# A change to a kernel

A Trainium2 kernel in Tile. Each change is traced through the code before it is run; then its result is given, and at the end why.

## The inputs

From the reference program:

~~~python
D_MODEL = 1024
BATCH = 1
SEQ = 256
DEPTH = 2
D_NSA = 512
D_LRU = 512
D_CONV = 512
D_MIX = D_NSA + D_LRU + D_CONV
HEAD_DIM = 64
N_HEADS = D_NSA // HEAD_DIM
N_KV = 2
N_REP = N_HEADS // N_KV
KV_W = N_KV * HEAD_DIM
L_CMP = 32
S_CMP = 16
CMP_HIDDEN = 256
L_SLC = 64
K_SEL = 16
WINDOW = 512
Q_BLOCK = 128
N_BRANCH = 3
ROPE_THETA = 10000.0
LRU_BLOCKS = 8
LRU_BLOCK_W = D_LRU // LRU_BLOCKS
LRU_CONV = 4
LRU_C = 8.0
CONV_K = 31
EPS = 1e-6
NEG = -1e30
FORCE = 1e4
COL_SIZES = (D_NSA, KV_W, KV_W, KV_W, KV_W, KV_W, KV_W, N_HEADS * N_BRANCH,
             D_NSA, D_LRU, D_LRU, D_CONV, D_CONV, D_CONV)
N_IN = D_NSA * 2 + KV_W * 6 + N_HEADS * N_BRANCH + D_LRU * 2 + D_CONV * 3
DEPTH_2 = 1
GRID_W = 64
CTX_LEN = 256
N_MOD = 6
MLA_HEADS = 4
MLA_Q_RANK = 256
MLA_KV_RANK = 128
MLA_NOPE = 128
MLA_ROPE = 64
MLA_V = 128
MLA_QK = MLA_NOPE + MLA_ROPE
ROPE_AXIS = MLA_ROPE // 2
ROPE_BASE = 10000.0
ML_HEADS = 4
ML_QK = 64
ML_V = 128
ML_CHUNK = 64
CONV_W = 3
PEER_HEADS = 8
def setup_inputs(seed=0):
    out = dict(first_inputs(seed))
    for name, value in second_inputs(seed + 1).items():
        if name != "x":
            out[name + "_2"] = value
    return out
def setup_inputs(seed=0):
    import zlib
    import numpy as np
    out = dict(_drawn_inputs(seed))
    spreads = {}
    factors = {'norm_g': 3.872,
     'b_gate': 8.0,
     'cmp_pos': 8.0,
     'lru_b_a': 8.0,
     'lru_b_i': 8.0,
     'conv_dw_b': 3.957,
     'conv_ln_g': 6.725,
     'conv_ln_b': 7.409,
     'final_g': 2.676,
     'b_ada_2': 5.685,
     'g_norm1_2': 8.0,
     'g_cq_2': 8.0,
     'g_ckv_2': 8.0,
     'g_qn_2': 8.0,
     'g_kn_2': 8.0,
     'b_igate_2': 64.0,
     'g_mlstm_2': 64.0,
     'g_norm2_2': 29.051}
    for name, (base, spread) in spreads.items():
        noise = np.random.default_rng([zlib.crc32(name.encode()), seed]).standard_normal(out[name].shape)
        drawn = base * np.exp(spread * noise) if base else spread * noise
        out[name] = __import__('jax').numpy.asarray(drawn.astype(out[name].dtype))
    for name, factor in factors.items():
        out[name] = (out[name] * factor).astype(out[name].dtype)
    return out
~~~

## The kernel

This version passes the check below. Parts that the changes do not touch are left out, as marked.

~~~python
import numpy as np
import concourse.bacc as bacc
import concourse.bass as bass
import concourse.tile as tile
from concourse import mybir
from concourse.bass_utils import run_bass_kernel_spmd
F32 = mybir.dt.float32
F32R = mybir.dt.float32r
BF = mybir.dt.bfloat16
F16 = mybir.dt.float16
I32 = mybir.dt.int32
U32 = mybir.dt.uint32
AF = mybir.ActivationFunctionType
ALU = mybir.AluOpType
AX = mybir.AxisListType
PSUM = bass.MemoryType.PSUM
T = 256
D = 1024
EPS = 1e-6
NEG = -1e30
MAGIC = 1597463007.0
QC, KCC, VCC, KSC, VSC, KWC, VWC, GC, ZNC, UC, ZLC, GAC, GBC, ZCC = (
# ... lines 23 to 37 left out
CN = {}
_o = 0
for _n, _w in (("ident", 128), ("ones", 128), ("cmask", 128), ("rmask", 128), ("perm1", 128), ("perm2", 128),
               ("ltri", 128), ("utri", 128), ("iota", 128), ("cos2", 256), ("sin2", 256), ("bd4", 4),
               ("id32", 32), ("cmpm", 32), ("cmpv", 2), ("invf", 1), ("sel0", 1), ("sel1", 1), ("half", 2)):
    CN[_n] = (_o, _o + _w)
    _o += _w
NCN = _o
def _ktile(w, n):
    k, m = w.shape
    return w.reshape(k // 128, 128, m // n, n).transpose(2, 1, 0, 3)
def _pk(w):
    return w.reshape(w.shape[0] // 128, 128, w.shape[1]).transpose(1, 0, 2)
def _vec(v):
    return v.reshape(-1, 128).T
def constants():
    c = np.zeros((128, NCN), np.float32)
    def put(name, v):
        a, b = CN[name]
        c[:, a:b] = v
    p = np.arange(128)
    put("ident", np.eye(128))
    put("ones", 1.0)
    put("cmask", np.where(p[None, :] > p[:, None], NEG, 0.0))
    put("rmask", np.where(p[None, :] < p[:, None], NEG, 0.0))
    def perm(blk):
        m = np.zeros((128, 128))
        half = blk // 2
        for b in range(0, 128, blk):
            for i in range(half):
                m[b + half + i, b + i] = -1.0
                m[b + i, b + half + i] = 1.0
        return m
# ... lines 71 to 88 left out
        tt = b * 128 + p
# ... lines 90 to 96 left out
HP = [g * 4 + j for j in range(4) for g in range(2)]
def pack(inp):
# ... lines 99 to 137 left out
    def put(l, name, v):
        a, b = PB1[name]
        pb[l, :, a:b] = v
# ... lines 141 to 154 left out
    def put2(name, v):
        a, b = PB2[name]
        pb2[:, a:b] = v
# ... lines 158 to 161 left out
    put2("gckv", _vec(f["g_ckv_2"][0]))
    for nm, src in (("gq", "g_qn_2"), ("gk", "g_kn_2")):
        g = f[src][0]
        put2(nm + "n", g[:128, None])
        put2(nm + "r", np.concatenate([g[128:], g[128:]])[:, None])
# ... lines 167 to 197 left out
P = dict(np=5, glu=14, kv=35, kk=40, q=41, cmp=46, cmpd=5, w1n=62, cv0=32, cvd=35, att=57, attd=5, mix=137, woa=131, ln=145, pw2=160, wob=138, mod=5, ll=25000, sl=6000, nm=3, mt=(62, 80, 170, 243, 270), sp=29, L0=10, L1=196, S=369, B=504, u0=10, cx=125, h1=2, h2=6, X=16, lri=37, lnk=7, tp=2, tq=0, ta=0, ml=40, mld=2.6, rt=36, g0=-32, ga=104, gb=161, gc=157)
ORDER = [",0,C1c,E2,,3s,B,,DF,Aw,x,,y,zp,q,,,", "C,0,c1,2F3w,,D,E,sB,,,,Ax,y,z,p,q,,"]
PATTERN = "mmcmcccmmmcccmmcmaaaa"
def program(tc, A, dbg=lambda *a: None, stop=99):
# ... lines 202 to 204 left out
    def at(us):
        tc.cur_priority = 1000 + int(us * 1000)
    def mk(p, shape, dt=F32, tag=None, bufs=None):
        cnt[0] += 1
        kw = {} if bufs is None else {"bufs": bufs}
        return p.tile(list(shape), dt, name=f"{tag}_{cnt[0]}", tag=tag, **kw)
    def mm(out, lhsT, rhs, start, stop):
        return pe.matmul(out, lhsT, rhs, start=start, stop=stop)
    def tr(out, in_, ident):
        pe.transpose(out, in_, ident)
    def stt(out, a, s, b, op0, op1, e=None):
        return (e or dve).scalar_tensor_tensor(out, a, s, b, op0=op0, op1=op1)
    def ts(out, a, s1, s2, op0, op1=ALU.bypass, e=None):
        return (e or dve).tensor_scalar(out, a, s1, s2, op0=op0, op1=op1)
    def tt(out, a, b, op, e=None):
        return (e or dve).tensor_tensor(out, a, b, op=op)
    mul, add, sub = ALU.mult, ALU.add, ALU.subtract
    at(0)
    cp = tc.alloc_tile_pool(name="cp", bufs=1)
    wp = tc.alloc_tile_pool(name="wp", bufs=1)
    XT = mk(cp, [128, 8, T], tag="XT")
# ... lines 226 to 229 left out
    def C(name):
        a, b = CN[name]
        return cst[:, a:b]
    ident, ones = C("ident"), C("ones")
# ... lines 234 to 239 left out
    def P1(l, name):
        a, b = PB1[name]
        return pb1[l][:, a:b]
    def P2(name):
        a, b = PB2[name]
        return pb2[:, a:b]
# ... lines 246 to 249 left out
    LOAD_LEAD, SPLIT_LEAD = P["ll"], P["sl"]
    NRAW, NSP, NWA, NWM = 5, 3, 2, 2
    def wload(src, shape, tag="w", bufs=NRAW, pl=wp):
        p = tc.cur_priority
        tc.cur_priority = max(p - LOAD_LEAD, 2000)
        w = mk(pl, shape, tag=tag, bufs=bufs)
        nc.sync.dma_start(w, src)
        tc.cur_priority = p
        return w
    def wsplit(src, shape, tag="w"):
        w = wload(src, shape, tag)
        p = tc.cur_priority
        tc.cur_priority = max(p - SPLIT_LEAD, 0)
        hi = mk(wp, shape, F32R, tag=tag + "h", bufs=NSP)
        act.activation(hi, w, AF.Copy)
        lo = mk(wp, shape, F32R, tag=tag + "l", bufs=NSP)
        if first_splits:
            with tc.issue_after(first_splits.pop()):
                ins = tt(lo, w, hi.bitcast(F32), sub)
        else:
            ins = tt(lo, w, hi.bitcast(F32), sub)
        tc.cur_priority = p
        if taps:
            behind(ins.ins, P["tp"] if p < 1000 * P["L1"] else P["tq"])
        return hi, lo
    first_splits = []
    taps = []
    def behind(ins, n):
        p = tc.cur_priority
        tc.cur_priority = p + 100000
        with tc.issue_after(ins):
            for _ in range(int(n)):
                if taps:
                    taps.pop(0)()
        tc.cur_priority = p
    def mm3(out, pairs, first=True, last=True, late=False):
        n = len(pairs)
        for i, (ah, al, bh, bl) in enumerate(pairs):
            mm(out, ah, bh, first and i == 0, False)
            if late:
                mm(out, al, bh, False, False)
            else:
                mm(out, ah, bl, False, False)
                mm(out, al, bh, False, last and i == n - 1)
        if late:
            for i, (ah, al, bh, bl) in enumerate(pairs):
                mm(out, ah, bl, False, last and i == n - 1)
    def rsqrt(p, v, shape, tag, bufs=2):
# ... lines 298 to 303 left out
        for _ in range(3):
# ... lines 305 to 312 left out
    ps = tc.alloc_tile_pool(name="ps", bufs=2, space=PSUM)
    PB = dict(acc=2, acx=1, s=2, t=1, o=1, c=1)
    turn = [0, 0]
    def psum(tag, shape):
        if tag == "acc":
            turn[1] = (turn[1] + 1) % 3
            tag = "acx" if turn[1] == 0 else "acc"
        return mk(ps, shape, tag=tag, bufs=PB[tag])
    def tpsum(shape):
        turn[0] ^= 1
        return psum("to"[turn[0]], shape)
# ... lines 324 to 326 left out
        acc = psum("s", [128, T])
# ... lines 328 to 343 left out
    def token_sums(p, srcs, scales=None):
        r, c = total(p, srcs, True, scales)
        acc = psum("s", [128, 2])
        for b in range(2):
            mm(acc[:, b:b + 1], r[:, b * 128:b * 128 + 128], ones[0:c, 0:1], True, True)
        return acc
    scaled = []
    def spread(p, y):
        bc = psum("t", [128, T])
        for b in range(2):
            dg = mk(p, [128, 128], tag="dg", bufs=2)
            ts(dg, ident, y[:, b:b + 1], None, mul)
            mm(bc[:, b * 128:b * 128 + 128], ones, dg, True, True)
        return bc
    def norm_rstd(p, srcs, dim, eps=EPS):
        return rstd(p, token_sums(p, srcs), dim, eps)
    def rstd(p, acc, dim, eps=EPS):
        v = mk(p, [128, 2], tag="nv", bufs=2)
        ts(v, acc, 1.0 / (32 * dim), eps, mul, add)
        return spread(p, rsqrt(p, v, [128, 2], "n"))
    hh = mk(cp, [128, 8, T], F32R, tag="hh")
    hl = mk(cp, [128, 8, T], F32R, tag="hl")
    def norm_apply(p, src, gain, shift=None, hi=None, lo=None, bc=None):
        if bc is None:
            bc = norm_rstd(p, [src[:, k] for k in range(8)], D)
# ... lines 369 to 391 left out
    b1 = tc.alloc_tile_pool(name="b1", bufs=1)
    lo64, hi64, full = slice(0, 64), slice(64, 128), slice(0, 128)
    def slot(tag, n, dt=F32, bufs=1):
        return mk(b1, [128, SLOTS[tag]], dt, tag=tag, bufs=bufs)[:, 0:n]
    SLOTS = dict(g1=2048, g2=2048, g3=2048, g4=2048, g5=2048, g6=2048, gz4=1024, cz=1024, lu=2180, cs=512, silc=258,
# ... lines 397 to 420 left out
    def tables():
# ... lines 422 to 427 left out
        BIG = 12582912.0
        HALFPI = 1.5707963267948966
        PI_IN = 3.1415925
# ... lines 431 to 448 left out
        act.activation(ab, ab, AF.Ln, bias=1.0)
# ... lines 450 to 465 left out
    def layer(l, L, hook=lambda n: None):
        at(L)
        last = norm_apply(b1, XT, P1(l, "ng"))
# ... lines 469 to 474 left out
        def proj2(i, t=None):
            acc = psum("acc", [128, 2, T])
            for q in range(2):
                if t is not None:
                    at(L + t + 2.6 * q)
                wh, wl = wsplit(A["w1"][l, i + q], [128, 8, 128])
                mm3(acc[:, q], [(wh[:, k], wl[:, k], hh[:, k], hl[:, k]) for k in range(8)], late=i == 0)
            if t is not None:
                at(L + t + 5.2)
            return acc
        def rope(acc, n, outs):
            u = mk(b1, [128, 2, T], tag="tmp2", bufs=2)
            act.activation(u[:, 0:n], acc[:, 0:n], AF.Copy)
            rot = psum("s", [128, 2, T])
            mm(rot[:, 0:n], C("perm1"), u[:, 0:n], True, True)
            t2 = mk(b1, [128, 2, T], tag="tmp2b", bufs=2)
            tt(t2[:, 0:n], rot[:, 0:n], sinT[:, None, :].broadcast_to([128, n, T]), mul)
            tt(u[:, 0:n], u[:, 0:n], cosT[:, None, :].broadcast_to([128, n, T]), mul)
            for dst, sl in outs:
                tt(dst, u[sl, 0:n], t2[sl, 0:n], add)
# ... lines 495 to 514 left out
        for a, src in ((0, kcr[:, 0]), (1, kv[:, 1])):
# ... lines 516 to 565 left out
        def lru_in(i, t):
            u = proj2(8 + i, t)
            act.activation(ul[:, i:i + 2, 3:], u, AF.Copy)
# ... lines 569 to 607 left out
        def lru_gates(i):
            act.activation(xc[:, i], ul[:, i, 0:T], AF.Identity, scale=lcw[:, i * 4:i * 4 + 1], bias=lcb[:, i:i + 1])
            for j in range(1, 4):
                stt(xc[:, i], ul[:, i, j:j + T], lcw[:, i * 4 + j:i * 4 + j + 1], xc[:, i], mul, add)
            rp = psum("s", [128, 2, T])
            for w in range(2):
                mm(rp[:, w], wai[:, w, i], xc[:, i], True, True)
            act.activation(tha[:, i], rp[:, 0], AF.Tanh, scale=0.5, bias=hba[l][:, i:i + 1])
            act.activation(thi[:, i], rp[:, 1], AF.Tanh, scale=0.5, bias=hbi[l][:, i:i + 1])
# ... lines 617 to 633 left out
        def zpair(i):
            acc = proj2(20 + i)
            th = mk(b1, [128, 2, T], tag="tmp2", bufs=2)
            act.activation(th, acc, AF.Tanh, scale=0.5)
            stt(gz[:, i:i + 2] if i < 8 else gzc[:, i - 8:i - 6], th, 1.0, acc, add, mul)
# ... lines 639 to 645 left out
            def weights(bi, hs):
                w = mk(b1, [128, 8], tag="gsb", bufs=3)[:, hs]
                dve.reciprocal(w, sums[:, bi, hs])
                tt(w, w, gate[b][:, bi, hs], mul)
                return w
# ... lines 651 to 714 left out
        def pick(i):
            return (hh, hl, i) if i < 8 else (mch, mcl, i - 8)
        def msplit(i, src):
            h, lo, j = pick(i)
            act.activation(h[:, j:j + 2], src, AF.Copy)
            tt(lo[:, j:j + 2], src, h[:, j:j + 2].bitcast(F32), sub)
# ... lines 721 to 739 left out
        def conv_proj(n, pw):
            acc = psum("acc", [128, 2, T])
            for q in range(2):
                for k in range(4):
                    mm(acc[:, q], pw[k // 2][:, k % 2, (n + q) * 128:(n + q + 1) * 128], cv[:, k], k == 0, k == 3)
            stt(gzc[:, n:n + 2], acc, 0.5, gzc[:, n:n + 2], mul, mul)
            msplit(8 + n, gzc[:, n:n + 2])
# ... lines 747 to 749 left out
        def load_pw():
            pw.extend(wload(A["pw2"][l, :, k:k + 2], [128, 2, 512], "wa", NWA, b1) for k in (0, 2))
# ... lines 752 to 794 left out
    modt = mk(cp, [128, 48, 2], tag="modt")
    sc0 = mk(cp, [128, 8], tag="sc0")
    mg = {}
# ... lines 798 to 801 left out
        def prep():
            nc.sync.dma_start(pb2, A["pb2"])
            cT = P2("c").rearrange("p (k w) -> p k w", w=2)
            pool.memset(sc, 0.0)
            s2 = sc[:, :, 0:2]
            act.activation(s2, cT, AF.Tanh, scale=0.5)
            stt(s2, s2, 1.0, cT, add, mul)
            ts(s2, s2, 0.5, None, mul)
            act.activation(sc0, sc[:, :, 0], AF.Copy)
# ... lines 811 to 833 left out
    def modsum(acc, m, k):
        w = wload(A["wada"][m, k], [128, 4, 256]).rearrange("p j c -> p (j c)")
        s = sc0[:, k:k + 1]
        if k == 0 and m != 5:
            ts(acc, w, s, None, mul)
        else:
            stt(acc, w, s, acc, mul, add)
# ... lines 841 to 856 left out
    def second(C0, S):
# ... lines 858 to 860 left out
        CX = slot("g1", 2048).rearrange("p (k t) -> p k t", k=8)
# ... lines 862 to 864 left out
        H = [(chh, chl), (hh, hl)]
# ... lines 866 to 874 left out
        def proj(w, tiles, t):
            acc = psum("acc", [128, 2, T])
            h, lo = H[w]
            for q, i in enumerate(tiles):
                at(t + 2.6 * q)
                wh, wl = wsplit(A["w2t"][i], [128, 8, 128])
                mm3(acc[:, q], [(wh[:, k], wl[:, k], h[:, k], lo[:, k]) for k in range(8)], late=w == 1 and i < 2)
            at(t + 2.6 * len(tiles))
            return acc
        def natural(name, w, t):
            accs = [psum("acc", [128, 512]) for _ in range(2)]
            h, lo = H[w]
            for i, k0 in enumerate(range(0, 8, 2)):
                at(t + 2.6 * i)
                wh, wl = wsplit(A[name][:, k0:k0 + 2], [128, 2, 512])
                for b in range(2):
                    bs = slice(b * 128, b * 128 + 128)
                    mm3(accs[b], [(h[:, k, bs], lo[:, k, bs], wh[:, k - k0], wl[:, k - k0]) for k in (k0, k0 + 1)],
                        k0 == 0, k0 == 6)
            return accs
        yield
        GT = mk(b1, [128, 4, 16], tag="GT")
# ... lines 897 to 907 left out
        def conv3(acc, i, outs):
            u = cu[ci[0] % 3]
            ci[0] += 1
            act.activation(u[:, 1:T + 1], acc, AF.Copy)
            y = mk(b1, [128, T], tag="tmp", bufs=3)
            act.activation(y, u[:, 0:T], AF.Copy, scale=cqk[:, 3 * i:3 * i + 1])
            for j in (1, 2):
                stt(y, u[:, j:j + T], cqk[:, 3 * i + j:3 * i + j + 1], y, mul, add)
            th = mk(b1, [128, T], tag="tmp", bufs=3)
            act.activation(th, y, AF.Tanh, scale=0.5)
            for dst, sl in outs:
                stt(dst, th[sl], 1.0, y[sl], add, mul)
        def gates(w, acc):
            gt = slot("hidr", T)[0:16]
            act.copy(gt, acc[64:80])
            gp = psum("t", [128, 2, 16])
            for b in range(2):
                tr(gp[:, b], gt[:, b * 128:b * 128 + 128], ident[0:16, 0:16])
            tt(GT[:, 2 * w:2 * w + 2], gp, bif[:, None, :].broadcast_to([128, 2, 16]), add)
        def kvr(w, t):
            acc = proj(w, (2, 7), t)
            act.activation(ckv[:, w], acc[:, 0], AF.Copy)
            gates(w, acc[:, 1])
            act.activation(skr[0:64, w], acc[0:64, 1], AF.Square)
            for sl in (lo64, hi64):
                act.activation(krr[sl, w], acc[0:64, 1], AF.Copy, scale=P2("gkr")[lo64])
        def keys(w, t):
            acc = proj(w, (5, 6), t)
            for r in range(2):
                conv3(acc[:, r], 2 + r, [(km[:, r, w], full)])
        def values(w, t):
            for b, acc in enumerate(natural("w2v", w, t)):
                act.activation(va[:, w * 2 + b, :, 0:128], acc.rearrange("p (h v) -> p h v", v=128), AF.Copy)
# ... lines 941 to 946 left out
        acc = psum("s", [128, T])
# ... lines 948 to 955 left out
        acc = psum("s", [128, 2, 2])
# ... lines 957 to 968 left out
        bc = spread(b1, y1)
# ... lines 970 to 979 left out
        X = S + P["X"]
# ... lines 981 to 983 left out
        def rope2(u, dst):
            rot = psum("s", [128, T])
            mm(rot, C("perm2"), u, True, True)
            t1 = mk(b1, [128, T], tag="tmp", bufs=3)
            tt(t1, u, C("cos2"), mul)
            t2 = mk(b1, [128, T], tag="tmp", bufs=3)
            tt(t2, rot, C("sin2"), mul)
            tt(dst, t1, t2, add)
# ... lines 992 to 996 left out
        act.activation(lf, lf, AF.Ln, bias=1.0)
# ... lines 998 to 1001 left out
        before = {0: (((1, 2, 3), (0, 1, 2)), ((2, 3), (0, 1)), ((3,), (0,))),
                  1: (((0, 2), (1, 3)), ((3,), (0,)), ((2, 3), (0, 1)), ((2,), (1,)))}
        def tiles(v, ix, dl):
            return v[:, ix[0]:ix[-1] + 1:(ix[1] - ix[0] if len(ix) > 1 else 1), dl]
# ... lines 1006 to 1047 left out
        bc = norm_rstd(b1, [cq[:, k] for k in range(2)], 256)
# ... lines 1049 to 1082 left out
        act.activation(u, accr, AF.Copy, scale=P2("gqr"))
# ... lines 1084 to 1111 left out
        for b, acc in enumerate(natural("w2o", 1, X + 31)):
# ... lines 1113 to 1130 left out
        for q in range(4):
            tr(rp[:, q * 128:q * 128 + 128], rk[:, q * 4:q * 4 + 4], ident)
        rkh, rkl = slot("blk", 512, F32R)[0:4], slot("cw2", 512, F32R)[0:4]
        act.activation(rkh, rp, AF.Copy)
        tt(rkl, rp, rkh.bitcast(F32), sub)
        for h in range(4):
            bc = psum("s", [128, 512])
            one = id8[0:4, h:h + 1].broadcast_to([4, 128])
            mm(bc, one, rkh, True, False)
            mm(bc, one, rkl, False, True)
            tt(kn[:, h], kn[:, h], bc, mul)
            hs = (lo64, hi64)[h % 2]
            tt(krz[hs, h], krf[hs], bc[hs], mul)
        pTs = slot("wa", 1024, bufs=NWA).rearrange("p (k t) -> p k t", k=4)
        def mla():
            for h in range(4):
                for b in range(2):
                    bs = slice(b * 128, b * 128 + 128)
                    s = psum("s", [128, 512])
                    mm(s, qn[:, h, bs], kn[:, h], True, False)
                    mm(s, qr[:, h // 2, bs], krz[:, h], False, True)
                    mx = mk(b1, [128, 2], tag="mmx", bufs=4)
                    dve.tensor_reduce(mx[:, 0:1], s, axis=AX.X, op=ALU.max)
                    rqc = rq[:, b * 4 + h:b * 4 + h + 1]
                    stt(mx[:, 1:2], mx[:, 0:1], -1.0, rqc, mul, mul)
                    pr = slot(("blk", "cw2")[b], 512)
                    sm = mk(b1, [128, 1], tag="msm", bufs=4)
                    act.activation(pr, s, AF.Exp, bias=mx[:, 1:2], scale=rqc, accum_out=sm)
                    dve.reciprocal(sm, sm)
                    ts(pr, pr, sm, None, mul)
                    pT = tpsum([128, 4, 128])
                    for kt in range(4):
                        tr(pT[:, kt], pr[:, kt * 128:(kt + 1) * 128], ident)
                    act.activation(pTs[:, :, bs], pT, AF.Copy)
                    yield
                o = psum("acc", [128, T])
                for kt in range(4):
                    mm(o, vml[:, kt, h * 128:(h + 1) * 128], pTs[:, kt], kt == 0, kt == 3)
                act.activation(chh[:, h], o, AF.Copy)
                tt(chl[:, h], o, chh[:, h].bitcast(F32), sub)
        hs = [slot(t, 512).rearrange("p (h v) -> p h v", h=4) for t in ("vsw", "kv")]
        def finish(r):
            ss = mk(b1, [128, 2, 2], tag="ss", bufs=2)
            for b in range(2):
                for e in range(2):
                    junk = mk(b1, [128, 128], tag="dg", bufs=2)
                    act.activation(junk, hs[b][:, 2 * r + e], AF.Square, accum_out=ss[:, b, e:e + 1])
            ss = ss.rearrange("p b e -> p (b e)")
            ts(ss, ss, 1.0 / 128, EPS, mul, add)
            y = rsqrt(b1, ss, [128, 4], "rl", 2)
            ts(y, y, 0.5, None, mul)
            rs = slice(2 * r, 2 * r + 2)
            for b in range(2):
                bs = slice(b * 128, b * 128 + 128)
                hv = hs[b][:, rs]
                tt(hv, hv, y[:, 2 * b:2 * b + 2, None].broadcast_to([128, 2, 128]), mul)
                hf = hv.rearrange("p h v -> p (h v)")
                tt(hf, hf, so[b][:, 256 * r:256 * r + 256], mul)
                tp = tpsum([128, 2, 128])
                for h in range(2):
                    tr(tp[:, h], hv[:, h], ident)
                act.activation(chh[:, 4 + 2 * r:6 + 2 * r, bs], tp, AF.Copy)
                tt(chl[:, 4 + 2 * r:6 + 2 * r, bs], tp, chh[:, 4 + 2 * r:6 + 2 * r, bs].bitcast(F32), sub)
        def cells():
            for r in range(2):
                qk = mk(cp, [128, 4, 2, T], tag=("hh", "hl")[r])
                for q in range(4):
                    acc = psum("acc", [128, 2, T])
# ... lines 1199 to 1201 left out
                for d in range(2):
                    W = []
                    g6 = slot("g6", 2048).rearrange("p (e q t c) -> p e q t c", e=2, q=4, t=2) if d else None
                    for e in range(2):
# ... lines 1206 to 1213 left out
                        E = g6[:, e] if d else slot("wm", 1024, bufs=NWM).rearrange("p (q t c) -> p q t c", q=4, t=2)
                        for q in range(2):
                            act.activation(E[:, q], mb[:, :, 0], AF.Exp, scale=-1.0, bias=av[:, q, dh:dh + 1])
                        if d == 0:
                            spec = ((2, slice(0, 2), m4[:, 1:3]), (3, slice(1, 2), m4[:, 3:4]))
                        else:
                            spec = ((2, slice(0, 1), m4[:, 1:2]), (3, slice(0, 2), m4[:, 0::3]))
                        for q, sl, src in spec:
                            act.activation(E[:, q, sl], src, AF.Exp, scale=-1.0, bias=av[:, q, dh:dh + 1])
                        q4 = qk[:, :, e].rearrange("p q (t c) -> p q t c", c=128)
                        tt(E[:, 0:2], E[:, 0:2], q4[:, 0:2], mul)
                        for q, sl, src in spec:
                            tt(E[:, q, sl], E[:, q, sl], q4[:, q, sl], mul)
                        W.append(E)
# ... lines 1228 to 1245 left out
                finish(r)
        gt1 = modt[:, 16:24, 0]
        def project(j):
            for n2 in range(4):
                wh, wl = wsplit(A["wo2"][j, n2], [128, 4, 256])
                acc = psum("acc", [128, 2, T])
                for q in range(2):
                    s = slice(q * 128, q * 128 + 128)
                    mm3(acc[:, q], [(wh[:, k, s], wl[:, k, s], chh[:, 4 * j + k], chl[:, 4 * j + k]) for k in range(4)])
                    n = n2 * 2 + q
                    stt(XT[:, n], acc[:, q], gt1[:, n:n + 1], XT[:, n], mul, add)
                yield
        steps = dict(m=mla(), c=cells(), a=project(0), x=modparts())
        n = 0
        for c in PATTERN:
# ... lines 1261 to 1263 left out
        for c in "mcxa":
            for _ in steps[c]:
                pass
        dbg("mix", chh.bitcast(F32))
        at(X + 93)
# ... lines 1269 to 1274 left out
        for q in range(2):
            for k in range(8):
                mm(bp[:, q:q + 1], w0[q][:, k], modt[:, 24 + k, 0:1], k == 0, k == 7)
        b0 = mk(b1, [128, 2], tag="nv4")
        act.activation(b0, bp, AF.Copy)
# ... lines 1280 to 1284 left out
        for q in range(2):
            act.activation(w0h[:, q], w0[q], AF.Copy)
            tt(w0l[:, q], w0[q], w0h[:, q].bitcast(F32), sub)
        xh = slot("g1", 2048, F32R).rearrange("p (k t) -> p k t", k=8)
        xl = slot("g5", 2048, F32R).rearrange("p (k t) -> p k t", k=8)
        at(X + 100)
        for n, _ in enumerate(project(1)):
            at(X + 101.5 + 2.6 * n)
            for k in (2 * n, 2 * n + 1):
                gk = mg["pr"][:, k:k + 1]
                act.activation(xh[:, k], XT[:, k], AF.Copy, scale=gk)
                stt(xl[:, k], XT[:, k], gk, xh[:, k].bitcast(F32), mul, sub)
            at(X + 100 + 2.6 * (n + 1))
        dbg("x2", XT)
        at(X + 111)
        ssum = token_sums(b1, [XT[:, k] for k in range(8)])
        v = mk(b1, [128, 2], tag="nv", bufs=2)
        ts(v, ssum, 1.0 / (32 * D), EPS, mul, add)
# ... lines 1303 to 1315 left out
        for b in range(2):
            for q in range(2):
                mm(sp[:, b, q], qs[:, q, b * 128:b * 128 + 128], sk0[:, q], True, True)
            stt(sca0[:, b], sp[:, b], y[:, b:b + 1], kb, mul, add)
        hh = mk(cp, [128, 8, T], F32R, tag="hh")
        hl = mk(cp, [128, 8, T], F32R, tag="hl")
        act.activation(rs2, y, AF.Copy)
        b1.release()
    def peer(B):
        pp = tc.alloc_tile_pool(name="pp", bufs=1, reuse_waits="tile")
        def pst(tag, shape):
            if tag == "v":
                turn[1] = (turn[1] + 1) % 4
                tag = ("acx", "c", "o", "t")[turn[1]]
            else:
                tag = dict(u="acc", g="s")[tag]
            return mk(ps, shape, tag=tag, bufs=PB[tag])
        at(B - 20)
        sk = mk(pp, [128, 16, 128], tag="sk")
        nc.sync.dma_start(sk, A["subk"])
        identr = mk(pp, [128, 128], F32R, tag="identr")
        act.activation(identr, ident, AF.Copy)
        hn = [mk(pp, [128, D], tag=f"hn{b}") for b in range(2)]
        eix = [mk(pp, [128, 8, 16], U32, tag=f"eix{b}") for b in range(2)]
        gat = [mk(pp, [128, 8, 16], tag=f"gat{b}") for b in range(2)]
        sca = mk(pp, [128, 7, 2, 2, 128], tag="sca")
        def scores(h, t):
            acc = pst("u", [128, 2, T])
            for q in range(2):
                at(t + 2.6 * q)
                wh, wl = wsplit(A["wpq"][2 * h + q], [128, 8, 128])
                mm3(acc[:, q], [(wh[:, k], wl[:, k], hh[:, k], hl[:, k]) for k in range(8)])
            at(t + 5.2)
            qs = mk(pp, [128, 2, T], tag="qs", bufs=2)
            act.activation(qs, acc, AF.Copy)
            sp = pst("g", [128, 2, 2, 128])
            for b in range(2):
                for q in range(2):
                    mm(sp[:, b, q], qs[:, q, b * 128:b * 128 + 128], sk[:, 2 * h + q], True, True)
            act.activation(sca[:, h - 1], sp, AF.Copy)
        def normed():
            bc = psum("t", [128, T])
            for b in range(2):
                dg = mk(pp, [128, 128], tag="dg", bufs=3)
                ts(dg, ident, rs2[:, b:b + 1], None, mul)
                mm(bc[:, b * 128:b * 128 + 128], ones, dg, True, True)
            t = mk(pp, [128, 2 * D], tag="G", bufs=NG).rearrange("p (k t) -> p k t", k=8)
            for k in range(8):
                stt(t[:, k], XT[:, k], mg["pr"][:, k:k + 1], bc, mul, mul)
                sh = modt[:, 24 + k, 0:1]
                act.activation(hh[:, k], t[:, k], AF.Identity, bias=sh)
            for k in range(8):
                stt(hl[:, k], t[:, k], modt[:, 24 + k, 0:1], hh[:, k].bitcast(F32), add, sub)
        def natural():
            for b in range(2):
                for d in range(2):
                    acc = pst("u", [128, 4, 128])
                    for k in range(4):
                        for i, x in enumerate((hh, hl)):
                            last = mm(acc[:, k], x[:, d * 4 + k, b * 128:b * 128 + 128], identr, i == 0, i == 1)
                    act.activation(hn[b][:, d * 512:d * 512 + 512], acc.rearrange("p a b -> p (a b)"), AF.Copy)
            return last
        def subscores(h, b, p):
            return sca0[:, b, p] if h == 0 else sca[:, h - 1, b, p]
        def decode(pos, si, n, c, out):
            pi = mk(pp, [128, 2, 16], U32, tag="pi", bufs=2)[:, :, 0:n]
            yield ts(pi[:, 0], pos, c.bit_length() - 1, None, ALU.logical_shift_right)
            yield ts(pi[:, 1], pos, c - 1, None, ALU.bitwise_and)
            pf = mk(pp, [128, 2, 16], tag="pf", bufs=2)[:, :, 0:n]
            yield dve.tensor_copy(pf, pi)
            sif = mk(pp, [128, 2, 16], tag="sif", bufs=2)[:, :, 0:c]
            yield dve.tensor_copy(sif, si[:, :, 0:c])
            oh = mk(pp, [128, 512], tag="oh", bufs=1)[:, 0:2 * n * c].rearrange("p (w k c) -> p w k c", w=2, k=n)
            io = C("iota")[:, None, 0:c].broadcast_to([128, n, c])
            if n == 16:
                yield tt(oh.rearrange("p w k c -> p (w k) c"), C("iota")[:, None, 0:c].broadcast_to([128, 2 * n, c]),
                         pf.rearrange("p w k -> p (w k)")[:, :, None].broadcast_to([128, 2 * n, c]), ALU.is_equal)
            else:
                for w in range(2):
                    yield tt(oh[:, w], io, pf[:, w, :, None].broadcast_to([128, n, c]), ALU.is_equal)
            for w in range(2):
                yield tt(oh[:, w], oh[:, w], sif[:, w, None, :].broadcast_to([128, n, c]), mul)
            ij = mk(pp, [128, 2, 16], tag="ij", bufs=2)[:, :, 0:n]
            if n == 16:
                yield dve.tensor_reduce(ij.rearrange("p w k -> p (w k)"), oh.rearrange("p w k c -> p (w k) c"),
                                        axis=AX.X, op=add)
            else:
                for w in range(2):
                    yield dve.tensor_reduce(ij[:, w], oh[:, w], axis=AX.X, op=add)
            yield stt(out, ij[:, 0], 128.0, ij[:, 1], mul, add)
        def routing(h, b):
            def top16(v, ix, src, n, part=(0, 1)):
                if 0 in part:
                    yield dve.max(v[:, 0:8], src)
                    yield dve.max_index(ix[:, 0:8], v[:, 0:8], src)
                if 1 in part:
                    w = mk(pp, [128, n], tag="tmp", bufs=2)
                    yield dve.match_replace(w, v[:, 0:8], src, -3e38)
                    yield dve.max(v[:, 8:16], w)
                    yield dve.max_index(ix[:, 8:16], v[:, 8:16], w)
            first = h == 0 and b == 0
            sv = mk(pp, [128, 2, 16], tag="sv", bufs=2)
            si = mk(pp, [128, 2, 16], U32, tag="si", bufs=2)
            best = mk(pp, [128, 16], tag="best", bufs=2)
            pos = mk(pp, [128, 16], U32, tag="pos", bufs=2)
            e = eix[b][:, h]
            for p in range(2):
                yield from top16(sv[:, p], si[:, p], subscores(h, b, p), 128, (0,) if first else (0, 1))
            if first:
                c8 = mk(pp, [128, 8, 8], tag="c8")
                yield tt(c8, sv[:, 0, 0:8, None].broadcast_to([128, 8, 8]),
                         sv[:, 1, None, 0:8].broadcast_to([128, 8, 8]), add)
                yield from top16(best, pos, c8.rearrange("p a b -> p (a b)"), 64, (0,))
                yield from decode(pos[:, 0:8], si, 8, 8, e[:, 0:8])
                yield None
                for p in range(2):
                    yield from top16(sv[:, p], si[:, p], subscores(h, b, p), 128, (1,))
            cand = mk(pp, [128, 16, 16], tag="cand", bufs=1)
            yield tt(cand, sv[:, 0, :, None].broadcast_to([128, 16, 16]),
                     sv[:, 1, None, :].broadcast_to([128, 16, 16]), add)
            yield from top16(best, pos, cand.rearrange("p a b -> p (a b)"), 256, (1,) if first else (0, 1))
            if first:
                yield from decode(pos[:, 8:16], si, 8, 16, e[:, 8:16])
            else:
                yield from decode(pos, si, 16, 16, e)
            g = gat[b][:, h]
            yield ts(g, best, best[:, 0:1], None, sub)
            sm = mk(pp, [128, 1], tag="sm", bufs=2)
            act.activation(g, g, AF.Exp, accum_out=sm)
            yield dve.reciprocal(sm, sm)
            yield ts(g, g, sm, None, mul)
        xn = XT.rearrange("p k t -> p (k t)").rearrange("p (b d) -> p b d", b=2)
        def residual(held):
            xp = [pst("v", [128, 4, 128]) for _ in range(4)]
            for b in range(2):
                for k in range(8):
                    with tc.issue_after(held.ins):
                        tr(xp[b * 2 + k // 4][:, k % 4], XT[:, k, b * 128:b * 128 + 128], ident)
            for i in range(4):
                act.activation(xn[:, i // 2, (i % 2) * 512:(i % 2) * 512 + 512],
                               xp[i].rearrange("p a b -> p (a b)"), AF.Copy)
        vacc = []
        side = []
        def experts(h, b, t, nside, chunks):
            if not vacc:
                vacc.extend(pst("v", [128, 512]) for _ in range(4))
            c = 0
            for n in chunks:
                s = mk(pp, [128, 4], tag="s", bufs=3)
                rows = []
                for j in range(n):
                    k = c + j
                    at(t + PICK * k)
                    G = mk(pp, [128, 2 * D], tag="G", bufs=NG)
                    pool.indirect_dma_start(out=G, out_offset=None, in_=A["uv"],
                                            in_offset=bass.IndirectOffsetOnAxis(ap=eix[b][:, h, k:k + 1], axis=0))
                    at(t + PICK * k + 6)
                    with tc.issue_after(placed.ins):
                        dot = dve.scalar_tensor_tensor(G[:, 0:D], G[:, 0:D], 1.0, hn[b], op0=mul, op1=mul,
                                                       accum_out=s[:, j:j + 1])
                    rows.append(G)
                    if j == n - 1:
                        act.activation(s[:, 0:n], s[:, 0:n], AF.Gelu)
                        w = mk(pp, [128, 4], tag="w4", bufs=3)
                        tt(w[:, 0:n], s[:, 0:n], gat[b][:, h, c:c + n], mul)
                    with tc.issue_after(dot.ins):
                        for _ in range(nside):
                            while side and next(side[0], 0) == 0:
                                side.pop(0)
                for j, G in enumerate(rows):
                    dg = mk(pp, [128, 128], tag="dg", bufs=3)
                    act.activation(dg, ident, AF.Copy, scale=w[:, j:j + 1])
                    for d in range(2):
                        mm(vacc[b * 2 + d], dg, G[:, D + d * 512:D + d * 512 + 512], h == 0 and c + j == 0,
                           h == 7 and c + j == 15)
                c += n
        PICK, NG = 2.5, 9
        U0 = B + P["u0"]
        at(B)
        fast = routing(0, 0)
        for ins in fast:
            if ins is None:
                break
            found = ins
        at(B + 2)
        with tc.issue_after(found.ins):
            normed()
        at(B + 7)
        with tc.issue_after(found.ins):
            for ins in fast:
                placed = ins
        at(B + 8)
        held = natural()
        first_splits.extend([found.ins] * 2)
        scores(1, B + 9)
        at(B + 16)
        residual(held)
        gtb = mk(pp, [128, 2, 512], tag="gtb")
        gs = mk(pp, [128, D], tag="gs")
        at(B + 10)
        pool.memset(gs, 0.0)
        nc.sync.dma_start(gs[0:1], A["bgate"])
        def gate_sums():
            for k in range(8):
                modsum(gs, 5, k)
                yield 1
            for hf in range(2):
                gp = pst("g", [128, 512])
                mm(gp, ones, gs[:, hf * 512:hf * 512 + 512], True, True)
                act.activation(gtb[:, hf], gp, AF.Copy)
        def finish(b):
            fin = mk(pp, [128, 2 * D], tag="G", bufs=NG)
            for d in range(2):
                o = fin[:, d * 512:d * 512 + 512]
                tt(o, vacc[b * 2 + d], gtb[:, d], mul)
                yield 1
                tt(o, o, xn[:, b, d * 512:d * 512 + 512], add)
                nc.sync.dma_start(A["out"][b * 128:b * 128 + 128, d * 512:d * 512 + 512], o)
                yield 1
        for r in range(16):
            nxt = [routing(q % 8, q // 8) for q in ((1, 2) if r == 0 else (r + 2,)) if q < 16]
            side[0:0] = nxt
            if r == 3:
                side.append(gate_sums())
            if r == 10:
                side.append(finish(0))
            if r < 6:
                scores(r + 2, U0 + 16 * PICK * r - 12)
            experts(r % 8, r // 8, U0 + 16 * PICK * r, 4 if r == 0 else 2, (4, 4, 4, 4) if r < 15 else (4, 4, 4, 2, 1, 1))
            at(U0 + 16 * PICK * (r + 1))
            while side and (side[0] in nxt or r in (6, 12)):
                for _ in side.pop(0):
                    pass
        at(U0 + 16 * PICK * 16 + 20)
        for _ in finish(1):
            pass
        pp.release()
    steps = modulation()
    at(P["mod"])
    steps.pop(0)()
    def hook(n, l):
        if n == 0:
            if l == 1:
                next(two)
            return
        for i in range(min(int(P["nm"]), len(steps)) if l == 0 else len(steps)):
            at(P["mt"][int(P["np"]) - len(steps)])
            steps.pop(0)()
    layer(0, P["L0"], lambda n: hook(n, 0))
    two = second(P["L1"] + P["cx"], P["S"])
    layer(1, P["L1"], lambda n: hook(n, 1))
    for _ in two:
        pass
    peer(P["B"])
    ps.release()
    wp.release()
    cp.release()
def kernel(**inputs):
    packed = pack(inputs)
    nc = bacc.Bacc("TRN2", target_bir_lowering=False, num_devices=1)
    A = {k: nc.dram_tensor(k, v.shape, mybir.dt.from_np(v.dtype), kind="ExternalInput").ap() for k, v in packed.items()}
    A["out"] = nc.dram_tensor("out", (T, D), F32, kind="ExternalOutput").ap()
    with tile.TileContext(nc, schedule_with_timeline_sim=True) as tc:
        program(tc, A)
    r = run_bass_kernel_spmd(nc, [packed], core_ids=[0])
    return np.asarray(r.results[0]["out"]).reshape(1, T, D)
~~~

## The check

Each version is built for the chip and then run in the instruction-level simulator with its race detector on. The run must end, and the outputs must be finite and agree with the reference within bounds. A version can fail by a data race, a semaphore race, a deadlock, NaN or inf, wrong values, a read of memory that it has not written, or a refusal by the build. The simulator fills memory that was never written with NaN and refuses most reads of bytes that still belong to an earlier tile. Tile gives a tile its slot at its first write; tiles of one tag take their slots in the order in which the code first writes them, while other ready work may be reordered; a deadlock over slots is found when the kernel is built.

## Change 1, to the kernel above

~~~diff
--- before.py
+++ after.py
@@ -1,3 +1,4 @@
+from contextlib import nullcontext
 import numpy as np
 import concourse.bacc as bacc
 import concourse.bass as bass
@@ -1339,12 +1340,13 @@
         eix = [mk(pp, [128, 8, 16], U32, tag=f"eix{b}") for b in range(2)]
         gat = [mk(pp, [128, 8, 16], tag=f"gat{b}") for b in range(2)]
         sca = mk(pp, [128, 7, 2, 2, 128], tag="sca")
-        def scores(h, t):
+        def scores(h, t, held=None):
             acc = pst("u", [128, 2, T])
             for q in range(2):
                 at(t + 2.6 * q)
                 wh, wl = wsplit(A["wpq"][2 * h + q], [128, 8, 128])
-                mm3(acc[:, q], [(wh[:, k], wl[:, k], hh[:, k], hl[:, k]) for k in range(8)])
+                with tc.issue_after(held.ins) if held else nullcontext():
+                    mm3(acc[:, q], [(wh[:, k], wl[:, k], hh[:, k], hl[:, k]) for k in range(8)])
             at(t + 5.2)
             qs = mk(pp, [128, 2, T], tag="qs", bufs=2)
             act.activation(qs, acc, AF.Copy)
@@ -1359,22 +1361,28 @@
                 dg = mk(pp, [128, 128], tag="dg", bufs=3)
                 ts(dg, ident, rs2[:, b:b + 1], None, mul)
                 mm(bc[:, b * 128:b * 128 + 128], ones, dg, True, True)
-            t = mk(pp, [128, 2 * D], tag="G", bufs=NG).rearrange("p (k t) -> p k t", k=8)
+            t = [mk(wp, [128, 4, 256], tag="w", bufs=NRAW) for _ in range(2)]
             for k in range(8):
-                stt(t[:, k], XT[:, k], mg["pr"][:, k:k + 1], bc, mul, mul)
-                sh = modt[:, 24 + k, 0:1]
-                act.activation(hh[:, k], t[:, k], AF.Identity, bias=sh)
-            for k in range(8):
-                stt(hl[:, k], t[:, k], modt[:, 24 + k, 0:1], hh[:, k].bitcast(F32), add, sub)
-        def natural():
-            for b in range(2):
-                for d in range(2):
-                    acc = pst("u", [128, 4, 128])
-                    for k in range(4):
+                o = t[k // 4][:, k % 4]
+                stt(o, XT[:, k], mg["pr"][:, k:k + 1], bc, mul, mul)
+                act.activation(o, o, AF.Identity, bias=modt[:, 24 + k, 0:1])
+            return t
+        def halves(t):
+            for k in range(0, 8, 2):
+                src = t[k // 4][:, k % 4:k % 4 + 2]
+                act.activation(hh[:, k:k + 2], src, AF.Copy)
+                tt(hl[:, k:k + 2], src, hh[:, k:k + 2].bitcast(F32), sub)
+        def natural(b, t=None):
+            bs = slice(b * 128, b * 128 + 128)
+            for d in range(2):
+                acc = pst("u", [128, 4, 128])
+                for k in range(4):
+                    if t is None:
                         for i, x in enumerate((hh, hl)):
-                            last = mm(acc[:, k], x[:, d * 4 + k, b * 128:b * 128 + 128], identr, i == 0, i == 1)
-                    act.activation(hn[b][:, d * 512:d * 512 + 512], acc.rearrange("p a b -> p (a b)"), AF.Copy)
-            return last
+                            mm(acc[:, k], x[:, d * 4 + k, bs], identr, i == 0, i == 1)
+                    else:
+                        tr(acc[:, k], t[d][:, k, bs], ident)
+                act.activation(hn[b][:, d * 512:d * 512 + 512], acc.rearrange("p a b -> p (a b)"), AF.Copy)
         def subscores(h, b, p):
             return sca0[:, b, p] if h == 0 else sca[:, h - 1, b, p]
         def decode(pos, si, n, c, out):
@@ -1444,16 +1452,13 @@
             act.activation(g, g, AF.Exp, accum_out=sm)
             yield dve.reciprocal(sm, sm)
             yield ts(g, g, sm, None, mul)
-        xn = XT.rearrange("p k t -> p (k t)").rearrange("p (b d) -> p b d", b=2)
-        def residual(held):
-            xp = [pst("v", [128, 4, 128]) for _ in range(4)]
-            for b in range(2):
-                for k in range(8):
-                    with tc.issue_after(held.ins):
-                        tr(xp[b * 2 + k // 4][:, k % 4], XT[:, k, b * 128:b * 128 + 128], ident)
-            for i in range(4):
-                act.activation(xn[:, i // 2, (i % 2) * 512:(i % 2) * 512 + 512],
-                               xp[i].rearrange("p a b -> p (a b)"), AF.Copy)
+        def residual(b):
+            for d in range(2):
+                xp = pst("u", [128, 4, 128])
+                cells = XT[:, 4 * d:4 * d + 4, b * 128:b * 128 + 128]
+                for k in range(4):
+                    tr(xp[:, k], cells[:, k], ident)
+                act.activation(cells, xp, AF.Copy)
         vacc = []
         side = []
         def experts(h, b, t, nside, chunks):
@@ -1482,12 +1487,19 @@
                         for _ in range(nside):
                             while side and next(side[0], 0) == 0:
                                 side.pop(0)
+                if h == 0 and b == 0 and c == 0:
+                    at(t + 6)
+                    with tc.issue_after(dot.ins):
+                        halves(tokens)
+                    first_splits.extend([dot.ins] * 2)
                 for j, G in enumerate(rows):
                     dg = mk(pp, [128, 128], tag="dg", bufs=3)
                     act.activation(dg, ident, AF.Copy, scale=w[:, j:j + 1])
                     for d in range(2):
-                        mm(vacc[b * 2 + d], dg, G[:, D + d * 512:D + d * 512 + 512], h == 0 and c + j == 0,
-                           h == 7 and c + j == 15)
+                        last = mm(vacc[b * 2 + d], dg, G[:, D + d * 512:D + d * 512 + 512], h == 0 and c + j == 0,
+                                  h == 7 and c + j == 15)
+                if h == 0 and b == 0 and c == 0:
+                    scores(1, t + 8, last)
                 c += n
         PICK, NG = 2.5, 9
         U0 = B + P["u0"]
@@ -1499,17 +1511,13 @@
             found = ins
         at(B + 2)
         with tc.issue_after(found.ins):
-            normed()
-        at(B + 7)
+            tokens = normed()
+        at(B + 3)
         with tc.issue_after(found.ins):
             for ins in fast:
                 placed = ins
-        at(B + 8)
-        held = natural()
-        first_splits.extend([found.ins] * 2)
-        scores(1, B + 9)
-        at(B + 16)
-        residual(held)
+        at(B + 4)
+        natural(0, tokens)
         gtb = mk(pp, [128, 2, 512], tag="gtb")
         gs = mk(pp, [128, D], tag="gs")
         at(B + 10)
@@ -1529,21 +1537,38 @@
                 o = fin[:, d * 512:d * 512 + 512]
                 tt(o, vacc[b * 2 + d], gtb[:, d], mul)
                 yield 1
-                tt(o, o, xn[:, b, d * 512:d * 512 + 512], add)
+                o4 = o.rearrange("p (k n) -> p k n", k=4)
+                tt(o4, o4, XT[:, 4 * d:4 * d + 4, b * 128:b * 128 + 128], add)
                 nc.sync.dma_start(A["out"][b * 128:b * 128 + 128, d * 512:d * 512 + 512], o)
                 yield 1
+        route = {}
         for r in range(16):
-            nxt = [routing(q % 8, q // 8) for q in ((1, 2) if r == 0 else (r + 2,)) if q < 16]
-            side[0:0] = nxt
             if r == 3:
                 side.append(gate_sums())
             if r == 10:
                 side.append(finish(0))
-            if r < 6:
-                scores(r + 2, U0 + 16 * PICK * r - 12)
-            experts(r % 8, r // 8, U0 + 16 * PICK * r, 4 if r == 0 else 2, (4, 4, 4, 4) if r < 15 else (4, 4, 4, 2, 1, 1))
-            at(U0 + 16 * PICK * (r + 1))
-            while side and (side[0] in nxt or r in (6, 12)):
+            for q in (1, 2) if r == 0 else (r + 2,):
+                if q < 16:
+                    route[q] = routing(q % 8, q // 8)
+            side[0:0] = [route[q] for q in (r + 1, r + 2) if q in route]
+            t = U0 + 16 * PICK * r
+            if r in (2, 4):
+                at(t)
+                residual(r // 2 - 1)
+            if r == 3:
+                at(t)
+                natural(1)
+            if 0 < r < 6:
+                scores(r + 2, t - 12)
+            experts(r % 8, r // 8, t, 3 if r < 2 else 2, (2, 2, 4, 4, 4) if r == 0 else (4, 4, 4, 4) if r < 15 else (4, 4, 4, 2, 1, 1))
+            if r == 0:
+                scores(2, t + 20)
+            at(t + 16 * PICK)
+            ahead = route.pop(r + 1, None)
+            for _ in ahead or ():
+                pass
+            side[:] = [x for x in side if x is not ahead and x not in route.values()]
+            while side and r in (6, 12):
                 for _ in side.pop(0):
                     pass
         at(U0 + 16 * PICK * 16 + 20)
~~~

### Trace

1. The diff, hunk by hunk.
- Import: `nullcontext` from the standard library.
- `scores(h, t, held=None)`: wraps `mm3` in `tc.issue_after(held.ins)`. It touches the PSUM tag `acc`, tags `w`, `wh`, `wl`, and `sca[:, h - 1]`.
- `normed`: `t` becomes two `[128, 4, 256]` tiles of tag `w` in `wp` instead of one `G` tile. ScalarE adds the shift in place, and the tiles are returned.
- `halves(t)`: new. It writes `hh` and `hl` in pairs.
- `natural(b, t=None)`: one token block, either transposing `t` or multiplying `hh`/`hl` by `identr`.
- `residual(b)`: transposes `XT` cells in place through PSUM tag `acc`; `xn` is removed.
- `experts`: after the rows of chunk 0 of (h=0, b=0) it emits `halves(tokens)`, and after that chunk's matmuls `scores(1, t + 8, last)`.
- Start-up: `scores(1, B + 9)`, the full `natural()` and `residual(held)` are removed; `natural(0, tokens)` stays.
- `finish`: adds `XT` cells instead of `xn`.
- Main loop: a `route` dictionary, moved `residual`, `natural(1)` and `scores`, and chunks `(2, 2, 4, 4, 4)` with `nside` 3 for r = 0.

2. `tokens` in tag `w`. A raw weight is 8*128 = 1024 fp32, or 4 KiB per partition, and each token tile is 4*256 = 1024 fp32, so the slot does not grow. Two of the five slots are held until `halves` and `natural(0, tokens)` have read them. Could a later load be needed first? In code order the next `wload` is the one in `scores(1)`, after `halves`. Three slots remain for its two loads, so no slot cycle appears here.

3. Values in `normed`. For k = 5, `t[1][:, 1]` gets `XT[:, 5] * gain * bc`, then the shift is added in place. `halves` with k = 4 takes `t[1][:, 0:2]`, writes `hh[:, 4:6]`, and the remainder goes to `hl`. This is the same split as before. `natural(0, tokens)` transposes `t[d][:, k, 0:128]` with the fp32 `ident` into an fp32 bank, and the copy fills `hn[0]`; channel d*512 + k*128 agrees. The transposes accumulate nothing, so a cleared bit in their bank harms nothing.

4. `first_splits`. `first_splits.extend([dot.ins] * 2)` stands before `scores(1)`, whose two `wsplit` calls pop both entries. No other `wsplit` comes between. The edge points backwards to a traced DVE instruction, so it forms no cycle by itself.

5. In-place `residual`. `residual(0)` comes at r = 2 and `residual(1)` at r = 4. The only other readers of `XT` in `peer` are `normed`, earlier in the code, and `finish`, at r = 10 and after the loop. For d = 1, cell k after the copy holds token on the partition and channel 512 + 128*k + n in the free dimension. `o4[p, k, n]` indexes the same element. The values agree, and the tracked write-after-read of `XT` closes this place.

6. PSUM. `vacc` takes four tiles of `pst("v")`; four consecutive turns cover `acx`, `c`, `o`, `t` from any start. `residual` and `natural` now use `acc`, with two banks, and release them after their copies. Inside `experts`, `scores(1)` uses `acc` and `s`, not the banks of `vacc`, so its starting matmuls clear no open accumulation; the zero region stated by the Trainium skill's PSUM notes is one bank over the quadrants written.

7. Who writes `sca` before its first read? The only writer is `act.activation(sca[:, h - 1], sp, AF.Copy)` in `scores`. The readers are the `top16` steps of `routing`, through `subscores(h, b, p)`, which returns `sca[:, h - 1, b, p]` for h > 0. Before the change `scores(1, B + 9)` ran ahead of the loop, and at r = 0 `scores(r + 2, ...)` ran ahead of `experts`. Both places are gone.

8. Trip r = 0 by hand. `for q in (1, 2)` makes `route[1] = routing(1, 0)` and `route[2] = routing(2, 0)`; `side[0:0]` puts them in `side` in that order. `0 < r < 6` is false, so no `scores` is emitted. Then `experts(0, 0, t, 3, (2, 2, 4, 4, 4))` starts.
Chunk 0 has n = 2. For j = 0 the gather and `dot` are traced, and then `for _ in range(nside)` calls `next(side[0], 0)` three times. The generator returns an instruction, which does not equal 0, so each call is one real step:
- `dve.max(v[:, 0:8], src)` with `src = sca[:, 0, 0, 0]`;
- `dve.max_index(...)` on the same `src`;
- `dve.match_replace(w, ..., src, -3e38)`.
For j = 1 three further steps follow: the second maximum and its index on `w`, then `dve.max` on `sca[:, 0, 0, 1]`.
Only after the loop over j come `halves(tokens)` and `scores(1, t + 8, last)`.

9. Can priority save it? `at(t + 8)` changes when ready work is chosen, but dependencies come from the order in which accesses are traced. The read of `sca[:, 0, 0, 0]` is traced first, so the later write by `scores(1)` becomes a write after a read and may not overtake it. `issue_after(last.ins)` also holds the matmuls of `scores(1)` behind chunk 0's expert matmuls. Nothing makes the read wait for the write, and `sca` has at that time no first write and hence no slot of its own.

10. Is `first` an escape? `first = h == 0 and b == 0` is false for `routing(1, 0)`, and `sca0` serves only h = 0. So the reads do go to `sca`.

11. The second route. `routing(1, 0)` has 10 steps for the two `top16`, 1 for `cand`, 5 for the final `top16`, 9 in `decode` and 3 for the gate: 28. `experts` at r = 0 takes 16*3 = 48 side steps, so `routing(2, 0)` starts at step 29 and reads `sca[:, 1, 0, 0]`. Its `scores(2, t + 20)` is emitted only after `experts` returns. This is the same fault again.

12. Remaining trips. At r = 1, `scores(3)` precedes `experts`, whose side work can reach `routing(3)`; r = 5 emits `scores(7)` ahead of `routing(7)`. `natural(1)` at r = 3 writes `hn[1]` long before r = 8 reads it. A half-run `routing(2)` is dropped from `side` but kept in `route` and put back at r = 1. These trips close.

13. Weighing. The fault of step 8 depends on no schedule: the first side step of the first expert row reads `sca` before any instruction in code order has written it. That is a read of unwritten bytes, or of bytes of an earlier tile under the new pool. A builder could instead reject or stall on a tile read without a slot, or the NaN could be what is noticed, but the kind of fault is the unwritten read. The forecast is a failure as G.

Verdict before the run: it reads memory that it has not written, or goes out of bounds (chance of passing: 4 in 100).

### Result

The version read memory that it had not written, or went out of bounds.

~~~text
RuntimeError: Attempt to read data for sbuf tensor sca_1240_7221 (id: 957) accessed memory that's potentially conflicting with
  - lu_1192_6923 (line 211, 
~~~

## Trying a fix

Steps 8 and 11 found this: `sca_1240_7221` is read before `scores` writes it, while its bytes still belong to `lu_1192_6923`; the message is cut there. A repair must keep `routing(1, 0)` behind `scores(1)` and `routing(2, 0)` behind `scores(2)`, leaving both calls where they are.

~~~diff
--- before.py
+++ after.py
@@ -1485,5 +1485,5 @@
                         tt(w[:, 0:n], s[:, 0:n], gat[b][:, h, c:c + n], mul)
                     with tc.issue_after(dot.ins):
-                        for _ in range(nside):
+                        for _ in range(nside if h or b or c else 0):
                             while side and next(side[0], 0) == 0:
                                 side.pop(0)
@@ -1551,5 +1551,5 @@
                 if q < 16:
                     route[q] = routing(q % 8, q // 8)
-            side[0:0] = [route[q] for q in (r + 1, r + 2) if q in route]
+            side[0:0] = [route[q] for q in ((1,) if r == 0 else (r + 1, r + 2)) if q in route]
             t = U0 + 16 * PICK * r
             if r in (2, 4):
~~~

Chunk 0 of r = 0 now takes no side step, so `scores(1)` is traced first. The other 14 rows offer 42 steps, enough for the 28 of `routing(1, 0)`. `routing(2, 0)` starts at r = 1, after `scores(2)`, and its 28 steps fit into 48. No tile is added. The remaining risk is a slot deadlock or a stale value in the new start-up order; none shows in the printed code. Chance of passing: 83 in 100.

The patched version passed the check.

The run confirms that the patched version passes; it was not run on a chip. The patch cures both orderings, though neither hunk was tested alone. It gives up the side work of chunk 0 and the start of `routing(2, 0)` during r = 0, where the 14 steps left of 42 go unused. Leaving both calls where they are was a choice, not a need: emitting `scores(2, t + 20)` inside `experts`, before `routing(1, 0)` runs out, would also put it ahead of the reads of `routing(2, 0)`.

## Why change 1 failed

The deciding rule is Tile's, which tracks dependencies from the accesses as they are traced: a write traced after its reader cannot feed it. The unchanged kernel was protected by `scores(1, B + 9)` before the loop and `scores(r + 2, ...)` before `experts`.

On a chip (not run) routing for head 1 would rank stale bytes and pick wrong experts, so the harm is real.

The trace in hindsight. The cause was reached. Steps 7 and 8 decided it, and they hold: of the six side steps of chunk 0, four read `sca` directly. The counts of step 11 hold too, so its second fault also stood in the code; the patched version lacks it, but no run showed it alone. The result settles step 13's doubt: the build neither rejected nor stalled, and the unwritten read was reported, with no NaN named. No finding on this fault rested on left-out lines.

To carry over. When a producer is moved into a loop that also steps generators reading its output, count generator steps in code order and confirm that the producer is emitted before the first reading step; a priority given by `at` cannot put it earlier.
